# A change to a kernel

A Trainium2 kernel in Tile for eight cores. Each change is traced through the code before it is run; then its result is given, and at the end why.

## The inputs

From the reference program:

~~~python
D_MODEL = 1024
BATCH = 1
SEQ = 1024
DEPTH = 1
MIX_WIDTH = D_MODEL
GLA_WIDTH = MIX_WIDTH // 2
POOL_WIDTH = MIX_WIDTH - GLA_WIDTH
GLA_HEADS = 4
GLA_DV = GLA_WIDTH // GLA_HEADS
GLA_DK = GLA_DV // 2
GLA_KEY_WIDTH = GLA_HEADS * GLA_DK
GLA_GATE_RANK = 16
GLA_TAU = 16.0
GLA_CHUNK = 64
POOL_WINDOWS = (2, 4, 8, 16)
POOL_GROUPS = len(POOL_WINDOWS)
POOL_GROUP_WIDTH = POOL_WIDTH // POOL_GROUPS
PEER_HEADS = 8
PEER_NKEYS = 128
PEER_EXPERTS = PEER_NKEYS * PEER_NKEYS
PEER_QDIM = 256
PEER_HALF = PEER_QDIM // 2
PEER_TOPK = 16
PEER_TOKEN_BLOCK = 128
N_MOD = 6
EPS = 1e-6
IN_SIZES = (GLA_KEY_WIDTH, GLA_KEY_WIDTH, GLA_WIDTH, GLA_WIDTH, GLA_GATE_RANK, GLA_GATE_RANK, POOL_WIDTH)
IN_COLS = sum(IN_SIZES)
IN_SPLITS = tuple(int(s) for s in np.cumsum(IN_SIZES)[:-1])
kernel_name = "hybrid_gla_pool_peer_encoder_layer"
_drawn_inputs = setup_float32
def setup_float32(seed: int = 0) -> dict:
    key = jax.random.key(0)
    ks = jax.random.split(key, 24)
    L, D = DEPTH, D_MODEL
    f32 = jnp.float32
    def nrm(k, shape, scale):
        return jax.random.normal(k, shape, f32) * scale
    def gain(k, shape):
        return 1.0 + 0.01 * jax.random.normal(k, shape, f32)
    return {
        "x": jax.random.normal(ks[0], (BATCH, SEQ, D), f32),
        "c": jax.random.normal(ks[1], (BATCH, D), f32),
        "w_mod": nrm(ks[2], (L, D, N_MOD * D), 0.5 * D ** -0.5),
        "b_mod": nrm(ks[3], (L, N_MOD * D), 0.01),
        "g_pre_mix": gain(ks[4], (L, D)),
        "g_post_mix": gain(ks[5], (L, D)),
        "w_in": nrm(ks[6], (L, D, IN_COLS), D ** -0.5),
        "w_alpha_f": nrm(ks[7], (L, GLA_GATE_RANK, GLA_KEY_WIDTH), GLA_GATE_RANK ** -0.5),
        "b_alpha_f": nrm(ks[8], (L, GLA_KEY_WIDTH), 0.01),
        "w_alpha_b": nrm(ks[9], (L, GLA_GATE_RANK, GLA_KEY_WIDTH), GLA_GATE_RANK ** -0.5),
        "b_alpha_b": nrm(ks[10], (L, GLA_KEY_WIDTH), 0.01),
        "g_gla_head": gain(ks[11], (L, GLA_WIDTH)),
        "w_pool": nrm(ks[12], (L, POOL_GROUPS, POOL_GROUP_WIDTH, POOL_GROUP_WIDTH), POOL_GROUP_WIDTH ** -0.5),
        "pool_scale": gain(ks[13], (L, POOL_WIDTH)),
        "w_out": nrm(ks[14], (L, MIX_WIDTH, D), MIX_WIDTH ** -0.5),
        "g_pre_ffn": gain(ks[15], (L, D)),
        "g_post_ffn": gain(ks[16], (L, D)),
        "w_peer_q": nrm(ks[17], (L, D, PEER_HEADS * PEER_QDIM), D ** -0.5),
        "peer_sub_keys": nrm(ks[18], (L, PEER_HEADS, 2, PEER_NKEYS, PEER_HALF), PEER_HALF ** -0.5),
        "peer_u": nrm(ks[19], (L, PEER_EXPERTS, D), D ** -0.5),
        "peer_v": nrm(ks[20], (L, PEER_EXPERTS, D), PEER_HEADS ** -0.5),
    }
def setup_float32(seed=0):
    import zlib
    import numpy as np
    out = dict(_drawn_inputs(seed))
    spreads = {}
    factors = {'g_pre_mix': 2.835,
     'g_post_mix': 3.119,
     'b_alpha_f': 7.443,
     'b_alpha_b': 6.528,
     'g_gla_head': 4.303,
     'pool_scale': 3.539,
     'g_post_ffn': 8.0}
    for name, (base, spread) in spreads.items():
        noise = np.random.default_rng([zlib.crc32(name.encode()), seed]).standard_normal(out[name].shape)
        drawn = base * np.exp(spread * noise) if base else spread * noise
        out[name] = jnp.asarray(drawn.astype(out[name].dtype))
    for name, factor in factors.items():
        out[name] = (out[name] * factor).astype(out[name].dtype)
    return out
def setup_inputs():
    return {k: jnp.asarray(v).astype(jnp.bfloat16) for k, v in setup_float32(0).items()}
~~~

## The kernel

This version passes the check below. Parts that the changes do not touch are left out, as marked.

~~~python
import numpy as np
import concourse.bass as bass
from concourse import mybir
from concourse.kernels.custom_comms.mesh import (
    tile_mesh_allgather_device,
    tile_mesh_alltoall_device,
    tile_mesh_reducescatter_device,
)
A = mybir.AluOpType
AF = mybir.ActivationFunctionType
X = mybir.AxisListType.X
BF = mybir.dt.bfloat16
F32 = mybir.dt.float32
I32 = mybir.dt.int32
RG = [list(range(8))]
EPS = 1e-6
AXES = ("core_a", "core_b", "hbm")
DEBUG = False
def input_shard_spec():
    return {
        "c": (None, AXES),
        "w_mod": (None, AXES, None),
        "peer_u": (None, AXES, None),
        "peer_v": (None, AXES, None),
    }
def _bands():
    S = 1024
# ... lines 28 to 41 left out
def _gla_consts():
    j = np.arange(128)[:, None]
    i = np.arange(128)[None, :]
    same = (j // 64) == (i // 64)
    mf = 0.125 * (same & (j <= i)).astype(np.float32)
    mb = 0.125 * (same & (j > i)).astype(np.float32)
    cm = np.ones((128, 1024), np.float32)
    cm[:, ::64] = 0.0
    return np.concatenate([mf, mb, cm], axis=1)
def kernel(tc, ins, outs):
    nc = tc.nc
    V, S_, T, P, SY = nc.vector, nc.scalar, nc.tensor, nc.gpsimd, nc.sync
    out = outs[0]
    ENG = {mybir.EngineType.PE, mybir.EngineType.DVE, mybir.EngineType.Activation}
    streams = [0]
    def nxt():
        streams[0] += 1
        return ("s", streams[0] % 3)
    def dbg(name, ap):
        if DEBUG:
            d = nc.dram_tensor("dbg_" + name, list(ap.shape), ap.dtype)
            nc.gpsimd.dma_start(out=d[:], in_=ap)
# ... lines 64 to 68 left out
    with tc.sbuf_pool(name="base", bufs=1) as bp, \
            tc.tile_pool(name="dram", bufs=1, space=bass.MemoryType.DRAM) as dp:
        gdr = dp.tile([16, 128], F32, name="gdr")
        scr = dp.tile([1, 4], F32, name="scr")
        ident = bp.tile([128, 128], F32, name="ident")
        identb = bp.tile([128, 128], BF, name="identb")
        onesf = bp.tile([128, 128], F32, name="onesf")
        UT = bp.tile([128, 8, 16, 128], BF, name="UT")
        vcol = bp.tile([128, 88], F32, name="vcol")
        mv = bp.tile([128, 48], F32, name="mv")
        xo = bp.tile([128, 1024], BF, name="xo")
        gs2 = bp.tile([128, 8], F32, name="gs2")
        gc = bp.tile([128, 16], F32, name="gc")
        h2hi = bp.tile([128, 8, 128], BF, name="h2hi")
        rcvG = bp.tile([128, 8, 66], F32, name="rcvG")
        rcvP = bp.tile([128, 8, 64], F32, name="rcvP")
        iot = bp.tile([128, 128], I32, name="iot")
        x1 = bp.tile([128, 1024], F32, name="x1")
        G2 = bp.tile([128, 1024], F32, name="G2")
        G1 = bp.tile([128, 1024], F32, name="G1")
        v16 = bp.tile([128, 16, 16], F32, name="v16")
        h2a = bp.tile([128, 8, 1024], BF, name="h2a", tag="h2a")
        nh = bp.tile([128, 8], F32, name="nh")
        V.memset(nh[:], -0.5)
        epst = bp.tile([128, 4], F32, name="epst")
# ... lines 94 to 96 left out
        P.affine_select(out=ident[:], in_=onesf[:], pattern=[[-1, 128]], compare_op=A.is_equal,
                        fill=0.0, base=0, channel_multiplier=1)
# ... lines 99 to 103 left out
        pz = pz_cm.__enter__()
# ... lines 105 to 108 left out
        xT = pz.tile([128, 8, 1024], BF, name="xT")
        W2 = pz.tile([128, 8, 2, 320], BF, name="W2")
        Wc = pz.tile([128, 8, 352], BF, name="Wc")
        payG = pz.tile([128, 8, 66], F32, name="payG")
        V.memset(payG[:, :, 64:66], 0.0)
        cT = pa.tile([128, 1], BF, name="cT")
        wm1 = pa.tile([128, 2048], BF, name="wm1")
        vra = pa.tile([56, 128], BF, name="vra")
        vrb = pz.tile([32, 128], BF, name="vrb")
        xn = [pa.tile([128, 2, 1024], BF, name=f"xn{i}") for i in range(4)]
        wm2 = pz.tile([128, 4096], BF, name="wm2", tag="wm2")
        wAb = pz.tile([32, 128], BF, name="wAb")
        bab = pz.tile([128, 1], BF, name="bab")
        band = pz.tile([128, 5, 128], F32, name="band")
        glac = pz.tile([128, 1280], F32, name="glac")
        win = ins["w_in"][0].rearrange("(k p) n -> p k n", p=128)
        V.memset(wAb[:], 0.0)
        def vload(dst, names):
            r0 = 0
            for nm in names:
                n = ins[nm].shape[1] // 128
                SY.dma_start(out=dst[r0:r0 + n, :], in_=ins[nm][0, :].rearrange("(k p) -> k p", p=128))
                r0 += n
# ... lines 132 to 139 left out
        c32 = pz.tile([128, 1], F32, name="c32")
        cth = pz.tile([128, 1], F32, name="cth")
        chl = pz.tile([128, 2], BF, name="chl")
# ... lines 143 to 147 left out
        modp = pz.tile([128, 48], F32, name="modp")
        mg1 = pz.tile([128, 8, 16], F32, name="mg1")
        mg2 = bp.tile([128, 8, 32], F32, name="mg2")
        def mod_mm(wmt, n):
            mps = ps1.tile([128, 512], F32, name="mps", tag="zn", bufs=2)
            for j in range(n):
                T.matmul(mps[:, 2 * j:2 * j + 2], wmt[:, j * 128:(j + 1) * 128], chl[:], start=True, stop=True)
            return mps
        def mod_red(mps, o, n):
            V.tensor_reduce(modp[:, o:o + n], mps[:, 0:2 * n].rearrange("p (j t) -> p j t", t=2), X, A.add)
        def mod_send(o, n, dst):
            tile_mesh_allgather_device(tc, dst[:], modp[:, o:o + n], "R p f -> S p R f", replica_groups=RG, stream=nxt())
        def mod_sum(src, o, n):
            V.tensor_reduce(mv[:, o:o + n], src[:].rearrange("p R f -> p f R"), X, A.add)
            V.tensor_tensor(mv[:, o:o + n], mv[:, o:o + n], vcol[:, 8 + o:8 + o + n], A.add)
# ... lines 163 to 165 left out
        ssx = pz.tile([128, 8], F32, name="ssx")
        junk = pz.tile([128, 1024], BF, name="junk", tag="jk")
        def x_tile(i, before=None):
            tp = ps1.tile([128, 1024], BF, name="tp", tag="tp", bufs=2)
            xi = xn[i // 2][:, i % 2, :]
            for k in range(8):
                T.transpose(tp[:, k * 128:(k + 1) * 128], xi[:, k * 128:(k + 1) * 128], identb[:])
            S_.activation(junk[:], xi, AF.Square, accum_out=ssx[:, i:i + 1])
            if before:
                before()
            V.tensor_copy(xT[:, :, i * 128:(i + 1) * 128], tp[:].rearrange("p (k t) -> p k t", k=8))
# ... lines 177 to 191 left out
        gsc = pz.tile([128, 8], F32, name="gsc")
        shl = pz.tile([128, 8, 2], BF, name="shl")
        Waf = pz.tile([128, 8, 32], F32, name="Waf", tag="g3")
        Wa = pz.tile([128, 8, 2, 32], BF, name="Wa")
        wA4 = pz.tile([128, 128], BF, name="wA4")
        wA = pz.tile([32, 128], F32, name="wA")
        aHL = pz.tile([128, 1024], BF, name="aHL", tag="waT")
        rstdN = pz.tile([128, 8], F32, name="rstdN")
        rbc = pz.tile([128, 1024], F32, name="rbc")
        u = [ps1.tile([64, 512], F32, name=f"u{hf}", tag=f"A{hf}", bufs=1) for hf in range(2)]
        g = [None, None]
        def u_mm(hf):
            for k in range(8):
                T.matmul(u[hf][:], Wa[:, k].rearrange("p a b -> p (a b)"), xT[:, k, hf * 512:(hf + 1) * 512],
                         start=k == 0, stop=k == 7)
        def a_hi(hf):
            S_.activation(aHL[0:64, hf * 512:(hf + 1) * 512], u[hf][:], AF.Copy)
        def a_lo(hf):
            sl = slice(hf * 512, (hf + 1) * 512)
            V.tensor_tensor(aHL[64:128, sl], u[hf][:], aHL[0:64, sl], A.subtract)
        def g_mm(hf):
            g[hf] = ps1.tile([128, 512], F32, name="g", tag="tp", bufs=2)
            T.matmul(g[hf][:], wA4[:], aHL[:, hf * 512:(hf + 1) * 512], start=True, stop=True)
        rhl = mg1[:, 0, :].bitcast(BF)[:, 0:16].rearrange("p (a b) -> p a b", a=2)
        def rstd_x(hf):
            c = slice(hf * 4, hf * 4 + 4)
            V.tensor_scalar(rstdN[:, c], ssx[:, c], 1.0 / 1024, EPS, A.mult, A.add)
            P.tensor_tensor(rstdN[:, c], rstdN[:, c], nh[:, c], A.pow)
            P.tensor_copy(rhl[:, 0, c], rstdN[:, c])
            P.tensor_tensor(rhl[:, 1, c], rstdN[:, c], rhl[:, 0, c], A.subtract)
        def rb_mm(hf):
            rb = ps1.tile([128, 512], F32, name="rb", tag="zn", bufs=2)
            for i in range(4):
                for hl in range(2):
                    T.matmul(rb[:, i * 128:(i + 1) * 128], rhl[:, hl, hf * 4 + i:hf * 4 + i + 1].to_broadcast([128, 128]),
                             identb[:], start=hl == 0, stop=hl == 1)
            S_.activation(rbc[:, hf * 512:(hf + 1) * 512], rb[:], AF.Copy)
        x_tile(0)
        x_tile(1)
        vps = ps1.tile([128, 1024], BF, name="vps", tag="tp", bufs=2)
        T.transpose(vps[:, 0:56], vra[:], identb[0:56, 0:56])
        V.tensor_copy(vcol[:, 0:56], vps[:, 0:56])
        wps = ps1.tile([128, 512], F32, name="wps", tag="zn", bufs=2)
# ... lines 235 to 245 left out
        x_tile(3, before=lambda: rstd_x(0))
# ... lines 247 to 252 left out
        x_tile(7, before=lambda: rstd_x(1))
# ... lines 254 to 257 left out
        def w2_lo(k):
            V.scalar_tensor_tensor(W2[:, k, 1, 0:128], Wc[:, k, 0:128], gsc[:, k:k + 1], W2[:, k, 0, 0:128], A.mult, A.subtract)
        for k in (4, 0, 5, 1, 6, 2, 7, 3):
            if k < 4:
                P.tensor_scalar(W2[:, k, 0, 0:128], Wc[:, k, 0:128], gsc[:, k:k + 1], None, A.mult)
            else:
                S_.activation(W2[:, k, 0, 0:128], Wc[:, k, 0:128], AF.Copy, scale=gsc[:, k:k + 1])
            if k < 4:
                w2_lo(k)
# ... lines 267 to 272 left out
        warm = pz.tile([128, 1], F32, name="warm")
        S_.activation(warm[:], nh[:, 0:1], AF.Softplus)
        zs_ = ps1.tile([128, 512], F32, name="zs_", tag="zn", bufs=2)
        def zs_mm(o, p, c0, c1):
            for k in range(8):
                T.matmul(zs_[0:p, o:o + 2], Wc[:, k, c0:c1], shl[:, k, :], start=k == 0, stop=k == 7)
        zs_mm(0, 32, 320, 352)
        za = pz.tile([32, 1], F32, name="za")
        zqd = pz.tile([128, 1], F32, name="zqd")
        zkd = pz.tile([128, 1], F32, name="zkd")
        zvd = pz.tile([128, 2], F32, name="zvd")
        ZB = pz.tile([128, 192], F32, name="ZB")
        V.tensor_reduce(za[:], zs_[0:32, 0:2], X, A.add)
        qk = [ps1.tile([128, 512], F32, name=f"qk{hf}", tag=f"B{hf}", bufs=1) for hf in range(2)]
        def qk_mm(hf, hl, ks=range(8)):
            for k in ks:
                T.matmul(qk[hf][:], W2[:, k, hl, 0:128], xT[:, k, hf * 512:(hf + 1) * 512],
                         start=k == ks[0] and hl == 0, stop=k == ks[-1] and hl == 1)
        qk_mm(0, 0, (4, 5, 6, 7, 0, 1, 2, 3))
        g_mm(1)
        nba = pz.tile([128, 1], F32, name="nba")
# ... lines 294 to 296 left out
        wout = pw.tile([128, 8, 1024], BF, name="wout")
        wpool = pw.tile([128, 4, 128], BF, name="wpool")
        skT = pw.tile([128, 16, 128], BF, name="skT")
        sk = pw.tile([128, 16, 128], BF, name="sk")
        uv = ins["peer_u"][0].rearrange("(j p) d -> p j d", p=128)
        us = [pw.tile([128, 2, 1024], BF, name=f"us{n}") for n in range(4)]
        def u_load(j2, eng=SY):
            eng.dma_start(out=us[j2][:], in_=uv[:, 2 * j2:2 * j2 + 2, :])
# ... lines 305 to 312 left out
        def u_tp(tag="tp"):
            j = units.pop(0)
            tp = ps1.tile([128, 1024], BF, name="tp", tag=tag, bufs=2)
            src = us[j // 2][:, j % 2, :] if j < 16 else sk[:, (j - 16) * 8:(j - 16) * 8 + 8, :].rearrange("p a b -> p (a b)")
            for k in range(8):
                T.transpose(tp[:, k * 128:(k + 1) * 128], src[:, k * 128:(k + 1) * 128], identb[:])
            return j, tp
        def u_ev(jt, eng):
            j, tp = jt
            dst = UT[:, :, j, :] if j < 16 else skT[:, (j - 16) * 8:(j - 16) * 8 + 8, :]
            if eng == "A":
                S_.activation(dst, tp[:].rearrange("p (k t) -> p k t", k=8), AF.Copy)
            else:
                V.tensor_copy(dst, tp[:].rearrange("p (k t) -> p k t", k=8))
        def u_units(n, eng):
            for _ in range(n):
                if units:
                    u_ev(u_tp(), eng)
        zu = ps1.tile([128, 512], F32, name="zu", tag="zn", bufs=2)
        T.matmul(zu[:, 0:1], wA[:], za[:], start=True, stop=True)
        V.scalar_tensor_tensor(nba[:], zu[:, 0:1], -1.0, bab[:], A.mult, A.subtract)
        sp = pz.tile([128, 1024], F32, name="sp", tag="g1")
        Bc = pz.tile([128, 1024], F32, name="Bc", tag="Bc")
        eb = pz.tile([128, 1032], F32, name="eb", tag="g2")
        enb = pz.tile([128, 1024], F32, name="enb", tag="g3")
        w2t = pz.tile([128, 2, 192], F32, name="w2t", tag="jk")
        def w2_hi(ks):
            for k in ks:
                S_.activation(W2[:, k, 0, 128:320], Wc[:, k, 128:320], AF.Copy, scale=gsc[:, k:k + 1])
                if k < 6:
                    P.tensor_scalar(w2t[:, k % 2, :], Wc[:, k, 128:320], gsc[:, k:k + 1], None, A.mult)
                    P.tensor_tensor(W2[:, k, 1, 128:320], w2t[:, k % 2, :], W2[:, k, 0, 128:320], A.subtract)
        w2_hi(range(3))
        for hf in range(2):
            sl = slice(hf * 512, (hf + 1) * 512)
            V.tensor_tensor(sp[:, sl], g[hf][:], rbc[:, sl], A.mult)
            S_.activation(sp[:, sl], sp[:, sl], AF.Softplus, scale=-1.0, bias=nba[:, 0:1])
# ... lines 350 to 355 left out
        def decay(hf):
            sl = slice(hf * 512, (hf + 1) * 512)
            V.tensor_tensor_scan(Bc[0:64, sl], glac[0:64, 256:768], sp[0:64, sl], 0.0, A.mult, A.add)
            V.tensor_tensor_scan(Bc[64:128, sl][:, ::-1], glac[64:128, 256:768], sp[64:128, sl][:, ::-1], 0.0, A.mult, A.add)
        def decay_exp(hf):
            sl = slice(hf * 512, (hf + 1) * 512)
            S_.activation(enb[:, sl], Bc[:, sl], AF.Exp, scale=1.0 / 16)
            S_.activation(eb[:, sl], Bc[:, sl], AF.Exp, scale=-1.0 / 16)
        q2 = pz.tile([128, 1024], F32, name="q2")
        k2 = pz.tile([128, 1024], F32, name="k2")
        def qk_raw(hf):
            sl = slice(hf * 512, (hf + 1) * 512)
            V.tensor_tensor(k2[64:128, sl], qk[hf][64:128], rbc[64:128, sl], A.mult)
            S_.activation(k2[0:64, sl], k2[64:128, sl], AF.Copy)
            V.tensor_tensor(q2[0:64, sl], qk[hf][0:64], rbc[0:64, sl], A.mult)
            S_.activation(q2[64:128, sl], q2[0:64, sl], AF.Copy)
        def qk_dec(hf):
            sl = slice(hf * 512, (hf + 1) * 512)
            V.scalar_tensor_tensor(k2[:, sl], k2[:, sl], zkd[:, 0:1], enb[:, sl], A.add, A.mult)
            V.scalar_tensor_tensor(q2[:, sl], q2[:, sl], zqd[:, 0:1], eb[:, sl], A.add, A.mult)
        decay(0)
        V.tensor_reduce(zvd[:, 0:1], zs_[:, 4:6], X, A.add)
        V.tensor_reduce(zvd[0:64, 1:2], zs_[0:64, 6:8], X, A.add)
        for o in (0, 64):
            V.tensor_reduce(zqd[o:o + 64, :], zs_[0:64, 2:4], X, A.add)
            V.tensor_reduce(zkd[o:o + 64, :], zs_[64:128, 2:4], X, A.add)
        for k in range(6, 8):
            V.scalar_tensor_tensor(W2[:, k, 1, 128:320], Wc[:, k, 128:320], gsc[:, k:k + 1], W2[:, k, 0, 128:320],
                                   A.mult, A.subtract)
        mps2 = mod_mm(wm2, 32)
        qk_mm(1, 1)
        zb = ps1.tile([128, 192], F32, name="zb", tag="zn", bufs=2)
        T.matmul(zb[:, 0:128], zvd[:, 0:1].to_broadcast([128, 128]), ident[:], start=True, stop=True)
        T.matmul(zb[:, 128:192], zvd[0:64, 1:2].to_broadcast([64, 128]), ident[0:64, 0:64], start=True, stop=True)
        decay_exp(0)
        qk_raw(0)
        S_.activation(ZB[:], zb[:], AF.Copy)
        mod_red(mps2, 16, 32)
        decay(1)
        decay_exp(1)
        qk_dec(0)
        vpb = ps1.tile([128, 1024], BF, name="vpb", tag="tp", bufs=2)
        T.transpose(vpb[:, 0:32], vrb[:], identb[0:32, 0:32])
        gam = pz.tile([128, 16], F32, name="gam")
        gz = pz.tile([128, 16], F32, name="gz")
        gz3 = pz.tile([128, 64, 16], F32, name="gz3", tag="g1")
        qk_raw(1)
        qk_dec(1)
        ebv = eb[:, 0:1024].rearrange("p (n c) -> p n c", c=64)
        V.tensor_copy(gam[0:64, :], ebv[0:64, :, 63])
        V.tensor_copy(gam[64:128, :], ebv[64:128, :, 0])
        V.tensor_copy(gz[:], gam[:])
        V.memset(gz[0:64, 0:1], 0.0)
        V.memset(gz[64:128, 15:16], 0.0)
        V.tensor_copy(vcol[:, 56:88], vpb[:, 0:32])
        zN = pz.tile([128, 8, 192], F32, name="zN")
        keN = pz.tile([128, 8, 128], F32, name="keN", tag="Bc")
        pzb = pz.tile([128, 2, 8, 64], BF, name="pzb", tag="waT")
        bandb = pz.tile([128, 2, 5, 128], BF, name="bandb", tag="Wu")
        def z_cols(c0, hf):
            zn = ps1.tile([128, 8, 64], F32, name="zn", tag="zn", bufs=2)
            for i in range(4):
                for k in range(8):
                    for hl in range(2):
                        T.matmul(zn[:, i, :], xT[:, k, (hf * 4 + i) * 128:(hf * 4 + i + 1) * 128],
                                 W2[:, k, hl, 128 + c0:192 + c0], start=k + hl == 0, stop=k + hl == 8)
            for i in range(4):
                t = hf * 4 + i
                S_.activation(zN[:, t, c0:c0 + 64], zn[:, i, :], AF.Copy, scale=rstdN[:, t:t + 1])
            hs = slice(hf * 4, hf * 4 + 4)
            P.tensor_tensor(zN[:, hs, c0:c0 + 64], zN[:, hs, c0:c0 + 64],
                            ZB[:, None, c0:c0 + 64].to_broadcast([128, 4, 64]), A.add)
            if c0 == 128:
                S_.activation(pzb[:, 0, hs], zN[:, hs, 128:192], AF.Copy)
                P.tensor_tensor(pzb[:, 1, hs], zN[:, hs, 128:192], pzb[:, 0, hs], A.subtract)
        def k_nat(hf):
            kp = ps1.tile([128, 512], F32, name="kp", tag="tp", bufs=2)
            for i in range(4):
                T.transpose(kp[:, i * 128:(i + 1) * 128], k2[:, (hf * 4 + i) * 128:(hf * 4 + i + 1) * 128], ident[:])
            S_.activation(keN[:, hf * 4:hf * 4 + 4, :].rearrange("p a b -> p (a b)"), kp[:], AF.Copy, scale=0.125)
        z_cols(0, 0)
        z_cols(0, 1)
        k_nat(0)
        k_nat(1)
        S_.activation(gz3[:], gz[:, None, :].to_broadcast([128, 64, 16]), AF.Copy)
        mod_send(16, 32, mg2)
        GS = pz.tile([128, 2, 8, 128], F32, name="GS", tag="wm2")
        sc, t2 = GS[:, 0], GS[:, 1]
        def scores(hf):
            sf = ps1.tile([128, 4, 128], F32, name="sf", tag=("tp", "A0")[hf], bufs=2 - hf)
            sb = ps1.tile([128, 4, 128], F32, name="sb", tag=("tp", "A1")[hf], bufs=2 - hf)
            for i in range(4):
                sl = slice((hf * 4 + i) * 128, (hf * 4 + i + 1) * 128)
                T.matmul(sf[:, i, :], k2[0:64, sl], q2[0:64, sl], start=True, stop=True)
                T.matmul(sb[:, i, :], k2[64:128, sl], q2[64:128, sl], start=True, stop=True)
            hs = slice(hf * 4, hf * 4 + 4)
            V.tensor_tensor(sc[:, hs, :], sf[:], glac[:, None, 0:128].to_broadcast([128, 4, 128]), A.mult)
            V.tensor_tensor(t2[:, hs, :], sb[:], glac[:, None, 128:256].to_broadcast([128, 4, 128]), A.mult)
            V.tensor_tensor(sc[:, hs, :], sc[:, hs, :], t2[:, hs, :], A.add)
        P.tensor_copy(bandb[:, 0], band[:])
        P.tensor_tensor(bandb[:, 1], band[:], bandb[:, 0], A.subtract)
        z_cols(128, 0)
        Ust = pz.tile([128, 1024], F32, name="Ust", tag="g3")
        U2 = [ps1.tile([128, 512], F32, name=f"U2{e}", tag=f"B{e}", bufs=1) for e in range(2)]
        U2b = [ps1.tile([128, 512], F32, name=f"U2b{e}", tag=f"A{e}", bufs=1) for e in range(2)]
        Us4 = Ust[:].rearrange("p (v i e) -> p v i e", i=8, e=2)
        gm = gam[:].rearrange("p (i e) -> p i e", e=2)
        for hf in range(2):
            if hf:
                z_cols(128, 1)
            for i in range(4):
                for e in range(2):
                    o = e * 64
                    T.matmul((U2, U2b)[hf][e][:, i * 64:(i + 1) * 64], keN[o:o + 64, hf * 4 + i, :],
                             zN[o:o + 64, hf * 4 + i, 0:64], start=True, stop=True)
            if hf == 0:
                mod_sum(mg2, 16, 32)
                V.tensor_tensor(gc[:, 0:8], mv[:, 16:24], vcol[:, 56:64], A.mult)
                V.tensor_tensor(gc[:, 8:16], mv[:, 40:48], vcol[:, 72:80], A.mult)
                V.scalar_tensor_tensor(gs2[:], mv[:, 32:40], 1.0, vcol[:, 64:72], A.add, A.mult)
            for e in range(2):
                V.tensor_tensor(Us4[:, :, hf * 4:hf * 4 + 4, e],
                                (U2, U2b)[hf][e][:, 0:256].rearrange("p (i v) -> p v i", v=64),
                                gm[:, hf * 4:hf * 4 + 4, e].unsqueeze(1).to_broadcast([128, 64, 4]), A.mult)
        Sx = pz.tile([128, 1032], F32, name="Sx", tag="g2")
        gzf = gz3[:].rearrange("p v n -> p (v n)")
        V.tensor_tensor_scan(Sx[0:64, 2:1026], gzf[0:64, :], Ust[0:64, :], 0.0, A.mult, A.add)
        V.tensor_tensor_scan(Sx[64:128, 0:1024][:, ::-1], gzf[64:128, ::-1], Ust[64:128, ::-1], 0.0, A.mult, A.add)
        scores(0)
        z_cols(64, 0)
        scores(1)
        gt = ps1.tile([128, 512], F32, name="gt", tag="B0", bufs=1)
        T.transpose(gt[0:16, 0:128], gc[:], ident[:])
        gct = pz.tile([16, 128], F32, name="gct", tag="gct")
        S_.activation(gct[:], gt[0:16, 0:128], AF.Copy)
        SY.dma_start(out=gdr[:], in_=gct[:])
        SY.dma_start(out=G1[:], in_=gdr[0:8, :].flatten().unsqueeze(0).to_broadcast([128, 1024]))
        z_cols(64, 1)
        payP = pz.tile([128, 8, 64], F32, name="payP", tag="jk")
        pp = ps1.tile([128, 8, 64], F32, name="pp", tag="zn", bufs=2)
        first = [True]
        def band_mm(i, m, src, last=False):
            prods = ((0, 0), (0, 1), (1, 0)) if m in (0, 2) else ((0, 0), (0, 1))
            for n, (bh, zh) in enumerate(prods):
                T.matmul(pp[:, i, :], bandb[:, bh, m, :], pzb[:, zh, src, :], start=first[0],
                         stop=last and n == len(prods) - 1)
                first[0] = False
        for i in range(8):
            band_mm(i, 0 if i == 0 else (2 if i == 7 else 1), i)
            if i > 0:
                band_mm(i, 3, i - 1, last=i == 7)
            if i < 7:
                band_mm(i, 4, i + 1)
        S_.activation(payP[:], pp[:], AF.Copy)
        tile_mesh_alltoall_device(tc, rcvP[:], payP[:], replica_groups=RG, stream=nxt())
        GB = pz.tile([128, 1024], F32, name="GB", tag="Bc")
        th = GB[:, 0:512].rearrange("p (a b) -> p a b", a=8)
        osq = GB[:, 512:1024].rearrange("p (a b) -> p a b", a=8)
        S_.activation(th, zN[:, :, 64:128], AF.Tanh, scale=0.5)
        S_.activation(warm[:], epst[:, 0:1], AF.Sqrt)
        V.scalar_tensor_tensor(th, th, 1.0, zN[:, :, 64:128], A.add, A.mult)
        for hf in range(2):
            O = ps1.tile([128, 4, 64], F32, name="O", tag=f"B{hf}", bufs=1)
            hs = slice(hf * 4, hf * 4 + 4)
            for i in range(4):
                T.matmul(O[:, i, :], sc[:, hf * 4 + i, :], zN[:, hf * 4 + i, 0:64], start=i == 0, stop=False)
            for i in range(4):
                for e in range(2):
                    n = 2 * (hf * 4 + i) + e
                    rows = slice(64 if n == 0 else 0, 64 if n == 15 else 128)
                    T.matmul(O[e * 64:e * 64 + 64, i, :], q2[rows, n * 64:n * 64 + 64],
                             Sx[rows, n + 1:n + 1 + 1024 - 15:16], start=False, stop=i == 3)
            S_.activation(osq[:, hs], O[:], AF.Square)
            V.scalar_tensor_tensor(payG[:, hs, 0:64], O[:], 0.5, th[:, hs], A.mult, A.mult)
            V.tensor_reduce(payG[:, hs, 64], osq[:, hs], X, A.add)
        tile_mesh_alltoall_device(tc, rcvG[:], payG[:], replica_groups=RG, stream=nxt())
        pz_cm.__exit__(None, None, None)
        p2_cm = tc.sbuf_pool(name="p2", bufs=1, reuse_waits="tile")
        p2 = p2_cm.__enter__()
        us += [p2.tile([128, 2, 1024], BF, name=f"us{n}") for n in range(4, 8)]
        wqv = ins["w_peer_q"][0].rearrange("(k p) n -> p k n", p=128)
        wq = [p2.tile([128, 8, 512], BF, name=f"wq{g}") for g in range(4)]
        def wq_load(g):
            for k in (0, 4):
                S_.dma_start(out=wq[g][:, k:k + 4, :], in_=wqv[:, k:k + 4, g * 512:(g + 1) * 512])
        mh = p2.tile([128, 8, 128], BF, name="mh")
        ml = p2.tile([128, 8, 128], BF, name="ml")
        ph = p2.tile([128, 4, 128], BF, name="ph")
        pl = p2.tile([128, 4, 128], BF, name="pl")
        junk = p2.tile([128, 1024], BF, name="junk2")
        def split(dst, src, scales):
            for f in range(4):
                c = vcol[:, scales + f:scales + f + 1]
                if f < 2:
                    S_.activation(mh[:, dst * 4 + f, :], src[0][:, f, :], AF.Copy, scale=c)
                else:
                    V.tensor_scalar(mh[:, dst * 4 + f, :], src[1][:, f - 2, :], c, None, A.mult)
            for f in (2, 3, 0, 1):
                V.scalar_tensor_tensor(ml[:, dst * 4 + f, :], src[f // 2][:, f % 2, :], vcol[:, scales + f:scales + f + 1],
                                       mh[:, dst * 4 + f, :], A.mult, A.subtract)
        tpl = ps1.tile([128, 4, 128], F32, name="tpl", tag="tp", bufs=2)
        for f in range(4):
            T.transpose(tpl[:, f, :], rcvP[:, 2 * f:2 * f + 2, :].rearrange("p a b -> p (a b)"), ident[:])
        S_.activation(ph[:], tpl[:], AF.Copy)
        V.tensor_tensor(pl[:], tpl[:], ph[:], A.subtract)
        pend = []
        yt = [ps1.tile([128, 2, 128], F32, name="yt", tag="zn", bufs=2) for _ in range(2)]
        pend.append(u_tp())
        for hl in range(2):
            for g in range(4):
                T.matmul(yt[g // 2][:, g % 2, :], wpool[:, g, :], (ph, pl)[hl][:, g, :], start=hl == 0 and g % 2 == 0,
                         stop=hl == 1 and g % 2 == 1)
        pend.append(u_tp())
        split(1, yt, 84)
        u_ev(pend.pop(0), "A")
        del yt
        MX = ((0, 512), (512, 256), (768, 256))
        mx = [ps1.tile([128, n], F32, name=f"mx{i}", tag=("A0", "A1", "B1")[i], bufs=1) for i, (_, n) in enumerate(MX)]
        rsh = p2.tile([128, 4], F32, name="rsh")
        rv = rcvG[:].rearrange("p (h e) f -> p h e f", e=2)
        onN = p2.tile([128, 4, 2, 64], F32, name="onN")
        V.tensor_tensor(rsh[:], rv[:, :, 0, 64], rv[:, :, 1, 64], A.add)
        S_.activation(rsh[:], rsh[:], AF.Sqrt, scale=1.0 / 128, bias=epst[:, 0:1])
        V.reciprocal(rsh[:], rsh[:])
        V.tensor_tensor(onN[:, 0:2], rv[:, 0:2, :, 0:64], rsh[:, 0:2].unsqueeze(2).unsqueeze(3).to_broadcast([128, 2, 2, 64]), A.mult)
        for h in (2, 3):
            S_.activation(onN[:, h], rv[:, h, :, 0:64], AF.Copy, scale=rsh[:, h:h + 1])
        def mix(fs, start, stop, parts):
            for hl, p in parts:
                c0, n = MX[p]
                for f in fs:
                    T.matmul(mx[p][:], (mh, ml)[hl][:, f, :], wout[:, f, c0:c0 + n],
                             start=start and f == fs[0] and hl == 0, stop=stop and f == fs[-1] and hl == 1)
        ton = [ps1.tile([128, 2, 128], F32, name="ton", tag="zn", bufs=2) for _ in range(2)]
        def heads():
            for f in range(4):
                T.transpose(ton[f // 2][:, f % 2, :], onN[:, f, :, :].rearrange("p a b -> p (a b)"), ident[:])
        mix((4, 5, 6, 7), True, False, ((0, 0), (0, 1), (0, 2)))
        heads()
        u_ev(pend.pop(0), "V")
        mix((4, 5, 6, 7), True, False, ((1, 0), (1, 1), (1, 2)))
        split(0, ton, 80)
        del ton
        mix((0, 1, 2, 3), False, True, ((0, 0), (1, 0)))
        for j2 in range(4, 8):
            u_load(j2, S_)
        wq_load(0)
        wq_load(1)
        mix((0, 1, 2, 3), False, True, ((0, 1), (1, 1), (0, 2), (1, 2)))
        sm = p2.tile([128, 8], F32, name="sm")
        mg = p2.tile([128, 1024], F32, name="mg")
        def sq(o, src, w):
            S_.activation(junk[:, 0:w], src, AF.Square, accum_out=sm[:, o:o + 1])
        for p, (c0, n) in enumerate(MX):
            sq(p, mx[p][:], n)
            V.tensor_tensor(mg[:, c0:c0 + n], mx[p][:], G1[:, c0:c0 + n], A.mult)
            if p == 1:
                V.tensor_scalar(sm[:, 3:4], sm[:, 0:1], sm[:, 1:2], 1.0 / 1024, A.add, A.mult)
                V.tensor_scalar(sm[:, 3:4], sm[:, 3:4], EPS, None, A.add)
        S_.activation(sm[:, 4:5], sm[:, 2:3], AF.Sqrt, scale=1.0 / 1024, bias=sm[:, 3:4])
        V.reciprocal(sm[:, 4:5], sm[:, 4:5])
        u_units(1, "A")
        wps = ps1.tile([128, 512], F32, name="wps", tag="zn", bufs=2)
        def warm_pe(n):
            for _ in range(n):
                T.matmul(wps[:], identb[:], xo[:, 0:512], start=True, stop=True)
        pend.append(u_tp())
        warm_pe(2)
        for p, (c0, n) in enumerate(MX):
            sl = slice(c0, c0 + n)
            V.scalar_tensor_tensor(x1[:, sl], mg[:, sl], sm[:, 4:5], xo[:, sl], A.mult, A.add)
            sq(5 + p, x1[:, sl], n)
        u_ev(pend.pop(0), "V")
        V.tensor_scalar(sm[:, 3:4], sm[:, 5:6], sm[:, 6:7], 1.0 / 1024, A.add, A.mult)
        V.tensor_scalar(sm[:, 3:4], sm[:, 3:4], EPS, None, A.add)
        S_.activation(sm[:, 4:5], sm[:, 7:8], AF.Sqrt, scale=1.0 / 1024, bias=sm[:, 3:4])
        V.reciprocal(sm[:, 4:5], sm[:, 4:5])
        pend += [u_tp(), u_tp("zn")]
        warm_pe(2)
        pend.append(u_tp())
        h2n = p2.tile([128, 1024], F32, name="h2n")
        S_.activation(h2n[:, 0:384], x1[:, 0:384], AF.Copy, scale=sm[:, 4:5])
        V.tensor_scalar(h2n[:, 384:1024], x1[:, 384:1024], sm[:, 4:5], None, A.mult)
        h2lo = p2.tile([128, 8, 128], BF, name="h2lo")
        h2f = p2.tile([128, 8, 128], F32, name="h2f")
        th2s = []
        def h2_ev(dst, b):
            for i in range(2):
                k = 2 * b + i
                if b % 2 == 0:
                    S_.activation(dst[:, k, :], th2s[b][:, i, :], AF.Identity, scale=gs2[:, k:k + 1], bias=mv[:, 24 + k:25 + k])
                else:
                    V.tensor_scalar(dst[:, k, :], th2s[b][:, i, :], gs2[:, k:k + 1], mv[:, 24 + k:25 + k], A.mult, A.add)
        for b in range(4):
            th2 = ps1.tile([128, 2, 128], F32, name="th2", tag=("A0", "A1", "B0", "B1")[b], bufs=1)
            for i in range(2):
                k = 2 * b + i
                T.transpose(th2[:, i, :], h2n[:, k * 128:(k + 1) * 128], ident[:])
            th2s.append(th2)
            h2_ev(h2hi, b)
        tile_mesh_allgather_device(tc, h2a[:].rearrange("p k (R t) -> p k R t", R=8), h2hi[:],
                                   "R p k t -> S p k R t", replica_groups=RG, stream=nxt())
        u_ev(pend.pop(1), "A")
        for b in range(4):
            h2_ev(h2f, b)
        wq_load(2)
        wq_load(3)
        del th2s, th2
        V.tensor_tensor(h2lo[:], h2f[:], h2hi[:], A.subtract)
# ... lines 665 to 667 left out
        sP = p2.tile([128, 16, 128], I32, name="sP")
        sF = sP[:].bitcast(F32)
        qhl = {}
        def s_mm(g):
            qh, ql = qhl[g]
            spn = ps1.tile([128, 4, 128], F32, name="spn", tag=f"A{g % 2}", bufs=1)
            for m in range(4):
                T.matmul(spn[:, m, :], qh[:, m, :], skT[:, g * 4 + m, :], start=True, stop=False)
                T.matmul(spn[:, m, :], ql[:, m, :], skT[:, g * 4 + m, :], start=False, stop=True)
            V.scalar_tensor_tensor(sP[:, g * 4:g * 4 + 4, :], spn[:].bitcast(I32), -128,
                                   iot[:, None, :].to_broadcast([128, 4, 128]), A.bitwise_and, A.bitwise_or)
        def rows(lo, hi):
            for r in range(lo, hi):
                tmp = p2.tile([128, 128], F32, name="tmp", bufs=2)
                V.max(v16[:, r, 0:8], sF[:, r, :])
                V.match_replace(tmp[:], v16[:, r, 0:8], sF[:, r, :], -3.0e38)
                V.max(v16[:, r, 8:16], tmp[:])
        def q_mm(g, qp, parts, ms=range(4)):
            for m in ms:
                for hl in parts:
                    for k in range(8):
                        T.matmul(qp[:, m, :], wq[g][:, k, m * 128:(m + 1) * 128], (h2hi, h2lo)[hl][:, k, :],
                                 start=k + hl == 0 and (len(parts) == 2 or m == 0),
                                 stop=k + hl == 8 and (len(parts) == 2 or m == 3))
        def q_ev(g, qp):
            qh = p2.tile([128, 4, 128], BF, name="qh", bufs=2)
            ql = p2.tile([128, 4, 128], BF, name="ql", bufs=2)
            S_.activation(qh[:], qp[:], AF.Copy)
            V.tensor_tensor(ql[:], qp[:], qh[:], A.subtract)
            qhl[g] = (qh, ql)
        qps = [ps1.tile([128, 4, 128], F32, name="qp", tag="zn", bufs=2) for _ in range(2)]
# ... lines 699 to 709 left out
        del qps
        rows(0, 4)
        for g in (2, 3):
            qp = ps1.tile([128, 4, 128], F32, name="qp", tag="zn", bufs=2)
# ... lines 714 to 716 left out
            s_mm(g - 1)
            rows(g * 4 - 4, g * 4 - 2)
            q_mm(g, qp, (0, 1), (2,))
            u_units(1, "A")
# ... lines 721 to 723 left out
            if g < 3:
                rows(g * 4 - 2, g * 4)
        u_units(1, "A")
        s_mm(3)
        u_units(32, "A")
        rows(10, 16)
        p2_cm.__exit__(None, None, None)
        pw_cm.__exit__(None, None, None)
        ps1_cm.__exit__(None, None, None)
        man.__exit__(None, None, None)
        with tc.sbuf_pool(name="p3", bufs=1, reuse_waits="tile") as p3, tc.psum_pool(name="ps3", bufs=1, reuse_waits="tile") as ps3, \
                tc.sbuf_pool(name="pv", bufs=1, side="right", reuse_waits="tile") as pv, \
                tc.manual_schedule(engines=ENG | {mybir.EngineType.Pool}):
            Vt = pv.tile([128, 16, 1024], BF, name="Vt")
# ... lines 738 to 742 left out
            Ag = p3.tile([128, 8, 16, 128], BF, name="Ag")
            i1T = p3.tile([128, 128], BF, name="i1T")
            i2T = p3.tile([128, 128], BF, name="i2T")
            gT = p3.tile([128, 128], BF, name="gT")
            ablk = [(hf, j) for hf in range(2) for j in range(16)]
            def a_blocks(n):
                for _ in range(n):
                    if not ablk:
                        return
                    hf, j = ablk.pop(0)
                    pa_ = ps3.tile([128, 4, 128], F32, name="pa_", tag="pa", bufs=4)
                    for k in range(8):
                        T.matmul(pa_[:].rearrange("p a b -> p (a b)"), UT[:, k, j, :], h2a[:, k, hf * 512:(hf + 1) * 512],
                                 start=k == 0, stop=k == 7)
                    S_.activation(Ag[:, hf * 4:hf * 4 + 4, j, :], pa_[:], AF.Gelu)
            a_blocks(8)
            with tc.sbuf_pool(name="pt", bufs=1, reuse_waits="tile") as pt:
                ix = pt.tile([128, 16, 16], I32, name="ix")
                ixf = pt.tile([128, 8, 2, 16], F32, name="ixf")
# ... lines 762 to 765 left out
                cand = pt.tile([128, 8, 50], F32, name="cand")
                code = pt.tile([128, 8, 50], F32, name="code")
# ... lines 768 to 774 left out
                c8 = pt.tile([128, 8, 16], F32, name="c8")
                ct = pt.tile([128, 8, 50], F32, name="ct")
                def top16(dst, src):
                    for h in range(8):
                        V.max(dst[:, h, 0:8], src[:, h, :])
                        V.match_replace(ct[:, h, :], dst[:, h, 0:8], src[:, h, :], -3.0e38)
                        V.max(dst[:, h, 8:16], ct[:, h, :])
                pos = pt.tile([128, 50], F32, name="pos")
                posk = pt.tile([128, 50], F32, name="posk")
# ... lines 784 to 786 left out
                ex = pt.tile([128, 8, 50], F32, name="ex")
                c1 = pt.tile([128, 8, 1], F32, name="c1")
# ... lines 789 to 793 left out
                msk = pt.tile([128, 8, 50], F32, name="msk")
# ... lines 795 to 798 left out
                kx = pt.tile([128, 8, 16], F32, name="kx")
                kg = pt.tile([128, 8, 16], F32, name="kg")
                top16(kx, code[:])
                top16(kg, ex[:])
                ki = pt.tile([128, 8, 16], I32, name="ki")
                kj = pt.tile([128, 3, 128], I32, name="kj")
# ... lines 805 to 809 left out
                i12 = pt.tile([128, 3, 128], BF, name="i12")
                V.tensor_copy(i12[:, 0:2, :], kj[:, 0:2, :])
                pf = pt.tile([128, 8, 16], F32, name="pf")
                V.tensor_copy(pf[:].rearrange("p a b -> p (a b)"), kj[:, 2, :])
                V.tensor_tensor(kg[:], kg[:], pf[:], A.subtract)
                zs = pt.tile([128, 8], F32, name="zs")
# ... lines 816 to 819 left out
                ep = ps3.tile([128, 1024], BF, name="ep", tag="pg", bufs=2)
# ... lines 821 to 827 left out
            NP, CH = 4, 16
            with tc.sbuf_pool(name="pe", bufs=1, reuse_waits="tile") as pe:
                Gr = [pe.tile([128, 8, 16, 32], BF, name=f"Gr{n}") for n in range(NP)]
                def c_mul(pn, hf, jh):
                    sel = (slice(None), slice(hf * 4, hf * 4 + 4), slice(jh * 8, jh * 8 + 8))
                    a = Ag[sel + (slice(pn * 32, pn * 32 + 32),)]
                    V.tensor_tensor(a, a, Gr[pn][sel], A.mult)
                with tc.sbuf_pool(name="pg", bufs=1, reuse_waits="tile") as pg:
                    io3 = pg.tile([128, 128, CH], BF, name="io3")
                    P.iota(io3[:], pattern=[[1, 128], [0, CH]], base=0, channel_multiplier=0,
                           allow_small_or_imprecise_dtypes=True)
                    for pn in range(NP):
# ... lines 840 to 842 left out
                        Gs = pg.tile([128, 8, 16, 32], BF, name="Gs", bufs=2)
                        for q in range(32 // CH):
                            t0 = pn * 32 + q * CH
                            bsh = [128, 128, CH]
                            E1 = pg.tile(bsh, BF, name="E1", bufs=2)
                            E2 = pg.tile(bsh, BF, name="E2", bufs=2)
# ... lines 849 to 851 left out
                            for b in range(CH // 4):
# ... lines 853 to 856 left out
                                gq = ps3.tile([128, 4, 128], F32, name="gq", **(dict(tag=f"y2{b // 2 % 2}", bufs=1) if b % 2 else dict(tag="pg", bufs=2)))
# ... lines 858 to 860 left out
                                S_.activation(Gs[:].rearrange("p s j t -> p (s j) t")[:, :, tt:tt + 4],
                                              gq[:].rearrange("p t e -> p e t"), AF.Copy)
                        tile_mesh_alltoall_device(tc, Gr[pn][:].rearrange("p s j t -> p s (j t)"),
                                                  Gs[:].rearrange("p s j t -> p s (j t)"), replica_groups=RG, stream=nxt())
# ... lines 865 to 872 left out
                with tc.sbuf_pool(name="py", bufs=1, reuse_waits="tile") as py:
                    ob = py.tile([128, 1024], BF, name="ob")
                    sm2 = py.tile([128, 4], F32, name="sm2")
                    jk = py.tile([128, 1024], BF, name="jk")
                    ov = out[0].rearrange("(r p) d -> p r d", p=128)
                    YT = [py.tile([128, 2048], BF, name=f"YT{n}") for n in range(2)]
                    r4s = [py.tile([128, 4, 256], F32, name=f"r4{n}") for n in range(2)]
                    rbs = [py.tile([128, 256], BF, name=f"rb{n}") for n in range(2)]
                    yg = py.tile([128, 1024], F32, name="yg")
                    x1t = py.tile([64, 256], F32, name="x1t")
                    G2t = py.tile([64, 256], F32, name="G2t")
                    ygt = py.tile([64, 256], F32, name="ygt")
                    obt = py.tile([64, 256], BF, name="obt")
                    blk = py.tile([64, 64], F32, name="blk")
# ... lines 887 to 890 left out
                    CHK = ((0, 64), (64, 32), (96, 16), (112, 16))
                    G0 = Gr[0][:].rearrange("p s j t -> p (s j t)")
                    G1_ = Gr[1][:].rearrange("p s j t -> p (s j t)")
                    PIECE = {(0, 0): (0, 4, G0[:, 0:2048]), (0, 1): (4, 4, G0[:, 2048:4096]),
# ... lines 895 to 898 left out
                    def b_piece(c, q, after=None, then=None):
                        t0, n = CHK[c]
                        d0, nd, r = PIECE[c, q]
                        Y = YT[turnY[0] % 2][:, 0:8 * nd * n].rearrange("p (s a t) -> p s a t", s=8, t=n)
                        Yt = YT[turnY[0] % 2][:, 0:8 * nd * n].rearrange("p (s t a) -> p s t a", s=8, t=n)
                        turnY[0] += 1
                        for a in range(nd):
                            dt = d0 + a if c < 3 else 2 * a + q
                            yp = ps3.tile([128, 512], F32, name="yp", tag="pa", bufs=4)
                            for j in range(16):
                                T.matmul(yp[:, 0:8 * n], Vt[:, j, dt * 128:(dt + 1) * 128],
                                         Ag[:, :, j, t0:t0 + n], start=j == 0, stop=j == 15)
                            ypv = yp[:, 0:8 * n].rearrange("p (s t) -> p s t", t=n)
                            S_.activation(Y[:, :, a, :] if c < 3 else Yt[:, :, :, a], ypv, AF.Copy)
                            if a == after:
                                then()
                        tile_mesh_alltoall_device(tc, r.rearrange("p (s f) -> p s f", s=8),
                                                  Y.rearrange("p s a t -> p s (a t)"), replica_groups=RG, stream=nxt())
                    def tree(c, q):
                        d0, nd, r = PIECE[c, q]
                        w = nd * CHK[c][1]
                        r4, rb = r4s[q % 2], rbs[q % 2]
                        f = r.rearrange("p (s f) -> p s f", s=8)
                        V.tensor_tensor(r4[:, :, 0:w], f[:, 0:4], f[:, 4:8], A.add)
                        V.tensor_tensor(r4[:, 0:2, 0:w], r4[:, 0:2, 0:w], r4[:, 2:4, 0:w], A.add)
                        V.tensor_tensor(rb[:, 0:w], r4[:, 0, 0:w], r4[:, 1, 0:w], A.add)
                    def fold(c, q):
# ... lines 926 to 928 left out
                        if c == 3:
                            o = y3[0:64, q * 128:(q + 1) * 128]
                            if q == 0:
                                T.matmul(o, rb[:, 0:64], identb[:], start=True, stop=True)
                            else:
                                for sr in range(8):
                                    T.matmul(o, r[:, sr * 64:sr * 64 + 64], identb[:], start=sr == 0, stop=sr == 7)
# ... lines 936 to 940 left out
                    def finish(c):
                        t0, n = CHK[c]
                        ts = slice(t0, t0 + n)
                        for dq in range(2):
                            sl = slice(dq * 512, (dq + 1) * 512)
                            S_.activation(jk[ts, sl], y2[dq][ts], AF.Square, accum_out=sm2[ts, dq:dq + 1])
                            V.tensor_tensor(yg[ts, sl], y2[dq][ts], G2[ts, sl], A.mult)
                        V.tensor_tensor(sm2[ts, 2:3], sm2[ts, 0:1], sm2[ts, 1:2], A.add)
                        S_.activation(sm2[ts, 3:4], sm2[ts, 2:3], AF.Sqrt, scale=1.0 / 1024, bias=epst[ts, 0:1])
                        V.reciprocal(sm2[ts, 3:4], sm2[ts, 3:4])
                        V.scalar_tensor_tensor(ob[ts], yg[ts], sm2[ts, 3:4], x1[ts], A.mult, A.add)
                    def send(c):
                        t0, n = CHK[c]
                        ts = slice(t0, t0 + n)
                        oa = bp.tile([128, 8, 1024], BF, name="oa", tag="h2a")
                        tile_mesh_allgather_device(tc, oa[ts], ob[ts], "R p f -> S p R f", replica_groups=RG, stream=nxt())
                        SY.dma_start(out=ov[ts], in_=oa[ts])
                    y2 = [ps3.tile([128, 512], F32, name=f"y2{dq}", tag=f"y2{dq}", bufs=1) for dq in range(2)]
# ... lines 959 to 970 left out
                    y3 = ps3.tile([128, 256], F32, name="y3", tag="pg", bufs=2)
                    sq = ps3.tile([64, 1], F32, name="sq", tag="pg", bufs=2)
# ... lines 973 to 981 left out
                    ot = py.tile([64, 8, 256], BF, name="ot")
# ... lines 983 to 990 left out
~~~

## The check

Each version is built for the chip and then run in the instruction-level simulator with its race detector on. The run must end, and the outputs must be finite and agree with the reference within bounds. A version can fail by a data race, a semaphore race, a deadlock, NaN or inf, wrong values, a read of memory that it has not written, or a refusal by the build. The simulator fills memory that was never written with NaN and refuses most reads of bytes that still belong to an earlier tile. Tile gives a tile its slot at its first write; tiles of one tag take their slots in the order in which the code first writes them, while other ready work may be reordered; a deadlock over slots is found when the kernel is built.

## Change 1, to the kernel above

~~~diff
--- before.py
+++ after.py
@@ -518,7 +518,9 @@
             O = ps1.tile([128, 4, 64], F32, name="O", tag=f"B{hf}", bufs=1)
             hs = slice(hf * 4, hf * 4 + 4)
             for i in range(4):
-                T.matmul(O[:, i, :], sc[:, hf * 4 + i, :], zN[:, hf * 4 + i, 0:64], start=i == 0, stop=False)
+                for e in range(2):
+                    r = slice(e * 64, e * 64 + 64)
+                    T.matmul(O[r, i, :], sc[r, hf * 4 + i, r], zN[r, hf * 4 + i, 0:64], start=i == 0, stop=False)
             for i in range(4):
                 for e in range(2):
                     n = 2 * (hf * 4 + i) + e
~~~

### Trace

1. The diff has one hunk, in the `O` loop. The single matmul per `i` (128 contraction rows, 128 output partitions) becomes two per `i`: `r` is 0:64 for e=0 and 64:128 for e=1, and it slices the partitions and columns of `sc`, the partitions of `zN`, and the output partitions of `O`. It touches one PSUM tile, `O` (tag `B0` for hf=0, `B1` for hf=1, `bufs=1`). No semaphore, pool, tag or tile size changes. The flags are unchanged: `start=i == 0, stop=False`.

2. Does dropping the off-diagonal blocks change the values? `sc` is `sf` times `glac[:, 0:128]` plus `sb` times `glac[:, 128:256]`. Both masks carry `same = (j // 64) == (i // 64)`. So `sc[0:64, t, 64:128]` and `sc[64:128, t, 0:64]` are zero, and finite scores leave zeros there. The two 64x64 products give the whole sum.

3. Operands: `sc[r, hf*4+i, r]` is 64 by 64, `zN[r, hf*4+i, 0:64]` is 64 by 64, and `O[r, i, :]` is 64 by 64. For e=1 both inputs start at partition 64 and the output at 64, so the array tile is (64,64); for e=0 it is (0,0). These are legal start partitions, and all operands are F32. Both inputs are fully written earlier by `scores` and `z_cols(0, ...)`, under the same names.

4. Do two `start=True` matmuls in one bank erase each other? At i=0, e=0 clears written-bits in quadrants 0 and 1, while e=1 clears quadrants 2 and 3. The Trainium skill's PSUM page limits the clear to the bank times the quadrants written. At i=1, columns 64:128 find clear bits in both halves and overwrite; i=3 does the same at 192:256. The later `q2`/`Sx` matmuls find set bits and add. Accumulation is right if the writes land one at a time.

5. Do they land one at a time? Formerly each score matmul held all 128 rows. Now the PE order for hf=0 is (0,0), (64,64), (0,0), (64,64) and so on. The tiles use disjoint rows and columns of the array. The tensor-engine page says matmuls on different tiles run concurrently, starting about 4 ns apart. Ordered completion does not separate their write streams.

6. In the loop itself, `O[0:64, i]` comes from row tile 0 and `O[64:128, i]` from row tile 64, in one bank. They lie in different quadrants. The vendor statement quoted on the PSUM page says different row tiles cannot access the same bank at the same time; the measured collision there is for one bank and one quadrant. This pair alone is suspicious, not settled.

7. At the boundary, hf=0, the last trips are i=3 e=0 at (0,0), writing `O[0:64, 3, :]`, and i=3 e=1 at (64,64). Next comes n=0: `rows = slice(64 if n == 0 else 0, ...)` gives 64:128, and the output is `O[0:64, 0, :]`, tile (64,0). Tiles (0,0) and (64,0) hold disjoint rows and write the same bank and the same quadrants 0 and 1. Only the (64,64) matmul lies between, and it occupies different columns. That is the measured collision case, with 64 fp32 columns each.

8. Does anything order these? All are on the PE queue and write one tile, so Tile gives queue order only, which does not suffice across row tiles. The n=0 inputs `q2` and `Sx` are already needed earlier or ready by then; no printed wait is placed between the matmuls. In the earlier form a full-height matmul preceded n=0 and shared its rows.

9. Other places: for hf=1, n=8 uses all 128 rows, overlapping both tiles. n=15 uses rows 0:64 after the full-height n=14. Elsewhere the kernel keeps row halves in separate tiles: `sf`/`sb`, and `U2{e}` with `U2b{e}`. The readers `osq` and `payG` come after the whole group, across engines, with Tile waits.

10. Weighing: values, flags, operand legality and space all hold. The fault found is unordered writes from different row tiles into the single bank of `O`, sharpest between i=3 e=0 and n=0 for hf=0, and already present between banks' halves at i=0. The remaining doubt is whether the check models PE tile concurrency at this grain. The forecast is a PSUM conflict reported as a data race.

Verdict before the run: it fails with a data race (chance of passing: 32 in 100).

### Result

The version failed with a data race.

~~~text
concourse.bass_interp.WorkerRaceCondition: Worker process crashed during simulation: 1 (exit code 1), 2 (exit code 1), 3 (exit code 1), 4 (exit code 1), 5 (exit code 1), 6 (exit code 1), 7 (exit code 1), 8 (exit code 1)
Worker 1 raised bass_rust.PsumBankConflict: PSUM bank conflict (core 0): PE WRITE(O_1202) and the earlier PE WRITE(O_1202) both use PSUM bank 6, partitions 0-31, and nothing orders them: the earlier instruction is PE instruction #1345 and engine PE is only synchronized with PE instructions through #1118. PSUM collision: two Tensor Engine matmuls from different row tiles (stationary operands at SBUF partitions 0 and 64, tiling mode 64x64) write the same PSUM bank quadrant (partitions 0-63 and 0-63) without ordering. The PE array runs different row tiles of one tiling mode concurrently; on trn2  [cut]
Prior Instruction I-1209 :  PE Matmult out=[dt.float32@O_1202_set+192:[[256, 64], [1, 64]]] in=[dt.float32@zN_626_set+576:[[1536, 64], [1, 64]], dt.float32@GS_790_set+384:[[2048, 64], [1, 64]]] start_tensor_calc=False stop_tensor_calc=False tile_size=(64, 64) tile_position=(0, 0)  layer=timed_kernel
Current Instruction I-1211 :  PE Matmult out=[dt.float32@O_1202_set:[[256, 64], [1, 64]]] in=[dt.float32@Sx_967_set+66049:[[1032, 64], [16, 64]], dt.float32@q2_539_set+65536:[[1024, 64], [1, 64]]] start_tensor_calc=False stop_tensor_calc=False tile_size=(64, 64) tile_position=(64, 0)  layer=timed_kernel
Prior Instruction Traceback:
File "kernel.py", line 523, in kernel
T.matmul(O[r, i, :], sc[r, hf * 4 + i, r], zN[r, hf * 4 + i, 0:64], start=i == 0, stop=False)
Current Instruction Traceback:
File "kernel.py", line 528, in kernel_k
~~~

## Trying a fix

Step 7 found it: I-1209 is `i=3`, `e=0` at position (0, 0), and I-1211 is `n=0` at (64, 0), both on bank 6 of `O_1202`. The message is cut after "on trn2". The mirror pair, `e=1` against `n=15` at `hf=1`, needs the same cure.

~~~diff
--- before.py
+++ after.py
@@ -521,5 +521,6 @@
                 for e in range(2):
                     r = slice(e * 64, e * 64 + 64)
-                    T.matmul(O[r, i, :], sc[r, hf * 4 + i, r], zN[r, hf * 4 + i, 0:64], start=i == 0, stop=False)
+                    kr = slice(0, 128) if e == hf else r
+                    T.matmul(O[r, i, :], sc[kr, hf * 4 + i, r], zN[kr, hf * 4 + i, 0:64], start=i == 0, stop=False)
             for i in range(4):
                 for e in range(2):
~~~

With `kr`, the 64x64 matmuls of bank `B0` all use row tile 64, and those of `B1` all use row tile 0. The other products take all 128 rows, adding the zero blocks of `sc`, so values and `start` clearing hold. The later `q2` products already follow that shape. Eight of sixteen score products stay halved. The remaining risk is a conflict between full-height and half-height matmuls, which the passing kernel already mixes in this bank. Chance of passing: 90 in 100.

The patched version passed the check.

The run confirms that the row-tile clash at `n=0` is gone; the patched version was not run on a chip. The patch cures it by leaving the 64x64 matmuls of each bank on one row tile, but gives up half the change: eight of sixteen score products again take 128 rows. The claim before the patch that the `n=15` pair "needs the same cure" is not shown: full-height products `n=8` to `n=14` stand between, and no run tested that half alone.

## Why change 1 failed

The rule is the PSUM page's in the Trainium skill: different row tiles of one tiling mode must not write one bank and quadrant unordered, and PE queue order does not order them.

The `n=0` line stands in the original kernel too. There every preceding score matmul spanned all 128 rows, so no 64-row tile at rows 0:64 was in flight beside it.

On a chip. A chip would likely be harmed. The PSUM page measured error 1004 for this pattern at 4 or more fp32 columns, and these matmuls have 64 (not run).

The trace in hindsight. The forecast of the trace was right, and step 7 decided it.

Step 10 goes wrong in "already present between banks' halves at i=0". Those two writes cover partitions 0-63 and 64-127 of one bank, so they share no quadrant. The check let them pass and stopped only at the `n=0` matmul, which comes later in the code. The patched version has no such pair left, so its pass adds nothing on this point.

That closes step 6's open doubt for the checker only. The vendor sentence on the PSUM page is bank-wide for row tiles, and no chip run is shown. Step 10's doubt whether the check models tile concurrency is settled: it does.

To carry over. When a full-height matmul is split into row tiles, compare each piece with the later matmuls on the same PSUM bank and quadrant. If another row tile of the same tiling mode writes there, PE queue order alone does not protect it.
